# A change to a kernel

A Trainium2 kernel in Tile. Each change is traced through the code before it is run; then its result is given, and at the end why.

## The inputs

From the reference program:

~~~python
D_MODEL = 1024
BATCH = 1
SEQ = 2048
DEPTH = 1
ATTN_HEADS = 4
ATTN_HEAD_DIM = 64
ATTN_V_DIM = 2 * ATTN_HEAD_DIM
ATTN_WIDTH = ATTN_HEADS * ATTN_V_DIM
QK_COLS = ATTN_HEADS * 2 * ATTN_HEAD_DIM
Q_BLOCK = 128
CONV_CHANNELS = D_MODEL // 2
CONV_WIDTH = 31
N_BRANCHES = 2
IN_COLS = 2 * QK_COLS + ATTN_WIDTH + 2 * CONV_CHANNELS + N_BRANCHES * D_MODEL
N_GROUPS = 4
EXPERTS_PER_GROUP = 8
N_EXPERTS = N_GROUPS * EXPERTS_PER_GROUP
EXPERT_FF = D_MODEL // 2
TOP_K = 2
MOE_BLOCK = 128
PLE_DIM = 256
EPS = 1e-6
kernel_name = "hybrid_diffattn_conformer_hmoe_block"
~~~

The reference program's inputs, by name, type and shape:

~~~text
x: float32 [1, 2048, 1024]
p: float32 [1, 1, 2048, 256]
norm_mix: float32 [1, 1024]
w_in: float32 [1, 1024, 4608]
b_conv_in: float32 [1, 1024]
b_gate: float32 [1, 2048]
q_norm: float32 [1, 2, 64]
k_norm: float32 [1, 2, 64]
lambda_q1: float32 [1, 64]
lambda_k1: float32 [1, 64]
lambda_q2: float32 [1, 64]
lambda_k2: float32 [1, 64]
subln: float32 [1, 128]
w_attn_out: float32 [1, 512, 1024]
conv_w: float32 [1, 31, 512]
conv_b: float32 [1, 512]
conv_ln_g: float32 [1, 512]
conv_ln_b: float32 [1, 512]
w_conv_out: float32 [1, 512, 1024]
b_conv_out: float32 [1, 1024]
w_o: float32 [1, 1024, 1024]
norm_ffn: float32 [1, 1024]
w_router_group: float32 [1, 1024, 4]
b_router_group: float32 [1, 4]
w_router_expert: float32 [1, 1024, 32]
b_router_expert: float32 [1, 32]
w1: float32 [1, 32, 1024, 512]
w3: float32 [1, 32, 1024, 512]
w2: float32 [1, 32, 512, 1024]
norm_ple: float32 [1, 1024]
w_ple_gate: float32 [1, 1024, 1024]
b_ple_gate: float32 [1, 1024]
w_ple_proj: float32 [1, 256, 1024]
~~~

## The kernel

This version passes the check below. Parts that the changes do not touch are left out, as marked.

~~~python
import math
from contextlib import ExitStack
import numpy as np
import concourse.bass as bass
import concourse.tile as tile
from concourse import mybir
F32 = mybir.dt.float32
F32R = mybir.dt.float32r
BF16 = mybir.dt.bfloat16
I32 = mybir.dt.int32
AF = mybir.ActivationFunctionType
ALU = mybir.AluOpType
AX = mybir.AxisListType
PSUM = bass.MemoryType.PSUM
DRAM = bass.MemoryType.DRAM
P = 128
S = 2048
D = 1024
NT = S // P
NK = D // P
H = 4
HD = 64
# ... lines 23 to 26 left out
NE = 32
NG = 4
EPG = 8
FF = 512
HALF = 1024
HT = HALF // P
NBLK = S // P
GATES_LATE = 12
PR_BUFS = 11
QK_AFTER = 10
LN_AFTER = (4, 9)
LOGITS_AFTER = 2
# ... lines 39 to 58 stand in the diff
    ("g_mix", 8), ("b_ca", 4), ("b_cg", 4), ("b_gate", 16), ("qg", 1), ("kg", 1), ("subln", 1),
    ("conv_w", 4 * CW), ("conv_b", 4), ("ln_g", 4), ("ln_b", 4), ("b_co", 8), ("g_ffn", 8),
):
    PV[_n] = (_o, _o + _w)
    _o += _w
NPV = _o
def f32(ap):
# ... lines 66 to 73 stand in the diff
        self.stop = stop
    def split(self, hi, lo, x, lo_eng=None):
        nc = self.nc
        nc.scalar.activation(hi, x, AF.Copy)
        (lo_eng or nc.vector).tensor_tensor(lo, x, f32(hi), ALU.subtract)
    def mm3(self, ps, lh, ll, rh, rl, start, stop):
        nc = self.nc
        nc.tensor.matmul(ps, lh, rh, start=start, stop=False)
        nc.tensor.matmul(ps, lh, rl, start=False, stop=False)
        nc.tensor.matmul(ps, ll, rh, start=False, stop=stop)
# ... lines 84 to 86 left out
    def build(self):
        tc, nc = self.tc, self.nc
        with ExitStack() as ctx:
            cp = ctx.enter_context(tc.tile_pool(name="const", bufs=1, reuse_waits="tile"))
            self.dr = ctx.enter_context(tc.tile_pool(name="scratch", bufs=1, space=DRAM, reuse_waits="tile"))
            self.consts(cp)
            dr = self.dr
            self.QH = dr.tile([H, P, S], F32R, name="QH")
            self.QL = dr.tile([H, P, S], F32R, name="QL")
            self.KH = dr.tile([H, P, S], F32R, name="KH")
            self.KL = dr.tile([H, P, S], F32R, name="KL")
            self.V = dr.tile([H, P, NT, 2, P], F32R, name="V")
            self.G = dr.tile([16, P, S], F32, name="G")
            self.AT = dr.tile([4, P, S], F32, name="AT")
            self.HD = dr.tile([S, D], F32, name="HD")
            self.T = dr.tile([S + PADS, D], F32, name="T")
            self.PJ = dr.tile([S // 2, D], F32, name="PJ")
            self.Y = dr.tile([2 * (S + PADS), D], F32, name="Y")
            self.ctx = ctx
            self.CT = dr.tile([4, P, S], F32, name="CT")
            with ExitStack() as uctx:
                self.up = uctx.enter_context(tc.tile_pool(name="u", bufs=1, reuse_waits="tile"))
                self.mix()
                self.attn()
            for st in ("keep", "merge", "moe", "ple"):
                if self.stop == st:
                    break
                getattr(self, st)()
    def keep(self):
        cp = self.ctx.enter_context(self.tc.tile_pool(name="keep", bufs=1, reuse_waits="tile"))
        self.gl = cp.tile([P, NT, NG], F32, name="gl")
        self.nc.vector.memset(self.base, 0.0)
# ... lines 119 to 124 stand in the diff
        cst = cp.tile([P, 4, P], F32, name="cst")
        self.pvt = cp.tile([P, NPV], F32, name="pvt")
        self.bc = cp.tile([P, 36 + 4 * HD], F32, name="bc")
        self.tokm = cp.tile([P, 2 * NT + 1], F32, name="tokm")
        self.maskb = cp.tile([P, P], BF16, name="maskb")
        self.identb = cp.tile([P, P], BF16, name="identb")
        self.trib = cp.tile([P, P], BF16, name="trib")
        self.ident = cst[:, 0, :]
# ... lines 133 to 137 left out
        self.onesb = cp.tile([P, P], BF16, name="onesb")
        nc.vector.memset(self.onesb, 1.0)
        self.st = cp.tile([P, H, NT], F32, name="st")
        self.neglam = cp.tile([P, 1], F32, name="neglam")
        self.s0 = cp.tile([P, H, NT], F32, name="s0")
        self.ones1 = cp.tile([P, 1], F32, name="ones1")
        nc.vector.memset(self.ones1, 1.0)
        self.eps = cp.tile([P, 1], F32, name="eps")
        nc.vector.memset(self.eps, EPS)
        self.qg8 = cp.tile([P, 1], F32, name="qg8")
        nc.scalar.activation(self.neglam, self.ones1, AF.Sqrt)
        def late():
            nc.sync.dma_start(cst, A["cst"])
            nc.sync.dma_start(self.pvt, A["pv"])
# ... lines 152 to 155 left out
            nc.gpsimd.dma_start(self.bc, A["bc"])
            nc.gpsimd.dma_start(self.tokm, A["tokm"])
        self.late_consts = late
    def rstd(self, pool, ss, shape, n, tag, bufs=None):
# ... lines 160 to 164 left out
    def mix(self):
        tc, nc, A = self.tc, self.nc, self.A
        with ExitStack() as ctx:
            sp = ctx.enter_context(tc.tile_pool(name="sp", bufs=2, reuse_waits="tile"))
            cvp = ctx.enter_context(tc.tile_pool(name="cv", bufs=1, reuse_waits="tile"))
            wp = ctx.enter_context(tc.tile_pool(name="w", bufs=4, reuse_waits="tile"))
            px = ctx.enter_context(tc.tile_pool(name="px", bufs=4, space=PSUM, reuse_waits="tile"))
            pp = ctx.enter_context(tc.tile_pool(name="pp", bufs=4, space=PSUM, reuse_waits="tile"))
# ... lines 173 to 176 left out
            def gate_weights(j):
                tiles = [wp.tile([P, 4, 384], dt, name=n, tag=n, bufs=b) for n, dt, b in (("wraw", F32, 2), ("wh", F32R, 4), ("wl", F32R, 4))]
                return self.gate_weights(j, [t.rearrange("p a b -> p (a b)")[:, :1024] for t in tiles])
            def weights(src, cols, parts=(0, 1), lo_eng=None):
                hs, ls = [], []
                for q in parts:
                    raw = wp.tile([P, 4, 384], F32, name="wraw", tag="wraw", bufs=2)[:, :, :cols]
                    nc.sync.dma_start(raw, src[q])
                    wh = wp.tile([P, 4, 384], F32R, name="wh", tag="wh")[:, :, :cols]
                    wl = wp.tile([P, 4, 384], F32R, name="wl", tag="wl")[:, :, :cols]
                    self.split(wh, wl, raw, lo_eng)
                    hs += [wh[:, i, :] for i in range(4)]
                    ls += [wl[:, i, :] for i in range(4)]
                return hs, ls
            steps = [("u", 0, 0), ("u", 0, 1)]
            for hf in range(2):
# ... lines 193 to 195 left out
                if hf == 0:
                    last = [[("gate", hf, j, (n,)) for j in range(ng - 3, ng)] for n in range(2)]
                    gates = gates[:-3] + last[0] + [("u", 1, 0)] + last[1] + [("u", 1, 1)]
# ... lines 199 to 204 left out
            held = {}
            def fetch(st):
                kind, hf, j, _ = st
                if st[:3] not in held:
                    if kind == "head":
                        w = weights(A["wqkv"][j], 384)
                    else:
                        w = gate_weights(j) if kind == "gate" else weights(A["wc"][j], 256)
                    held[st[:3]] = w
                return held[st[:3]]
            u, nu, w, self.taps, self.todo = None, ([[] for _ in range(NK)], [[] for _ in range(NK)]), None, [], []
            for i, st in enumerate(steps):
                if st[0] == "u":
                    raw, also = None, ()
                    if i == 0:
                        co = cvp.tile([P, 4, HALF], F32, name="co", tag="co")
                        raw = [co[:, q, :].rearrange("p (k t) -> p k t", k=2) for q in range(4)]
                        first = []
                        also = [self.late_consts]
                        also += [lambda q=q: first.append(weights(A["wc"][0], 256, (q,), nc.gpsimd)) for q in range(2)]
                    got = self.mix_u(st[1] * HALF, st[2], raw, also)
# ... lines 226 to 232 left out
                t0 = hf * HALF
# ... lines 234 to 239 left out
                nxt = [x for x in steps[i + 1 : i + 3] if x[0] != "u"]
# ... lines 241 to 266 left out
    def after(self, us, f):
# ... lines 268 to 273 left out
        for _, f in due:
# ... lines 275 to 282 left out
    def mix_u(self, t0, n, raw=None, also=()):
        nc, A, sp, px = self.nc, self.A, self.sp, self.px
        uh, ul = ([self.up.tile([P, 512], F32R, name=f"{x}{k}{n}", tag=f"{x}{k}{n}") for k in range(NK)] for x in ("uh", "ul"))
        a = t0 + n * 512
        src = A["xT"].rearrange("(k p) t -> p k t", p=P)
        ss = sp.tile([P, 4], F32, name="ss", tag="ss")
        for t in range(4):
            xt = sp.tile([P, D], F32, name="xt", tag=("qk", "vt")[t % 2])
            nc.sync.dma_start(xt, A["x"][a + t * P : a + (t + 1) * P, :])
            nc.scalar.activation(xt, xt, AF.Square, accum_out=ss[:, t : t + 1])
        xs = []
# ... lines 294 to 302 left out
        R = px.tile([P, 512], F32, name="R", tag="px")
# ... lines 304 to 310 left out
        ps = self.pp.tile([P, 512], F32, name="ps", tag="ps")
# ... lines 312 to 342 left out
    def gate_weights(self, j, tiles, lo_eng=None):
        raw, wh, wl = tiles
# ... lines 345 to 347 left out
    def mix_gate(self, j, t0, w, u, ns=(0, 1)):
# ... lines 349 to 357 left out
        (wh, wl), (uh, ul) = w, u
# ... lines 359 to 363 left out
                ps = self.pp.tile([P, 512], F32, name="ps", tag="ps")[:, :384]
# ... lines 365 to 386 left out
    def mix_qk(self, h, qn, c0):
# ... lines 388 to 394 left out
        for ps, gain, DH, DL in ((tq, self.qg8, self.QH, self.QL), (tk, self.pv("kg"), self.KH, self.KL)):
            hi = sp.tile([P, 512], F32R, name="qhi", tag="qhi")
            lo = sp.tile([P, 512], F32R, name="qlo", tag="qlo")
# ... lines 398 to 401 left out
    def mix_ln(self, co, t0, n):
        nc, gp, px = self.nc, self.gp, self.px
        c = [co[:, j, n * 512 : (n + 1) * 512] for j in range(4)]
        def total(parts):
            acc = gp.tile([P, 512], F32, name="lnacc", tag="lnacc", bufs=2)
            nc.gpsimd.tensor_tensor(acc, parts(0), parts(1), ALU.add)
            for j in (2, 3):
                nc.gpsimd.tensor_tensor(acc, acc, parts(j), ALU.add)
            return acc
# ... lines 411 to 431 left out
    def attn(self):
        tc, nc = self.tc, self.nc
        with ExitStack() as ctx:
            kp = ctx.enter_context(tc.tile_pool(name="kv", bufs=2, reuse_waits="tile"))
            sp = ctx.enter_context(tc.tile_pool(name="asp", bufs=2, reuse_waits="tile"))
            self.pS = ctx.enter_context(tc.tile_pool(name="pS", bufs=ATTN_PSUM[0], space=PSUM, reuse_waits="tile"))
            self.pO = ctx.enter_context(tc.tile_pool(name="pO", bufs=ATTN_PSUM[1], space=PSUM, reuse_waits="tile"))
            self.pT = ctx.enter_context(tc.tile_pool(name="pT", bufs=ATTN_PSUM[2], space=PSUM, reuse_waits="tile"))
            self.pp = ctx.enter_context(tc.tile_pool(name="pG", bufs=ATTN_PSUM[3], space=PSUM, reuse_waits="tile"))
# ... lines 441 to 446 left out
            groups = [(h, g) for h in range(H) for g in range(NT // 2)]
            def probs(h, g):
                if g == 0:
                    self.Kt = []
                    for m in range(2):
                        ms = slice(m * HD, (m + 1) * HD)
# ... lines 453 to 467 left out
            for n, hg in enumerate(groups):
# ... lines 469 to 480 left out
                last = pr
# ... lines 482 to 486 left out
    def attn_probs(self, h, g, Qt, Kt):
# ... lines 488 to 494 left out
        for qi in range(2):
# ... lines 496 to 499 left out
            for m in range(2):
# ... lines 501 to 506 left out
                for c, w in enumerate(ws):
                    n = max(w, 256)
                    last = c == nch - 1
# ... lines 510 to 551 left out
    def attn_out(self, h, g, prs, Vt):
# ... lines 553 to 555 left out
        for b in range(g + 1):
            tp = self.pT.tile([P, 2, 256], F32, name="tp", tag="tp")
            for j in range(2):
                for qi in range(2):
                    kt = 2 * b + j
                    src = prs[qi][kt // 4][0][:, 0, kt % 4 * P : (kt % 4 + 1) * P] if kt <= 2 * g + qi else self.zero
# ... lines 562 to 576 left out
    def merge(self):
        tc, nc, A = self.tc, self.nc, self.A
        with ExitStack() as ctx:
            mp = ctx.enter_context(tc.tile_pool(name="mm", bufs=1, reuse_waits="tile"))
            self.wp = ctx.enter_context(tc.tile_pool(name="mw", bufs=MERGE_W[1], reuse_waits="tile"))
            self.raws = MERGE_W[0]
            sp = ctx.enter_context(tc.tile_pool(name="msp", bufs=2, reuse_waits="tile"))
            pp = ctx.enter_context(tc.tile_pool(name="mpp", bufs=3, space=PSUM, reuse_waits="tile"))
            px = ctx.enter_context(tc.tile_pool(name="mpx", bufs=2, space=PSUM, reuse_waits="tile"))
            pr = ctx.enter_context(tc.tile_pool(name="mpr", bufs=1, space=PSUM, reuse_waits="tile"))
# ... lines 587 to 602 left out
            def branch(src, q, tag):
                hi = mp.tile([P, 2048], F32R, name=tag + "h", tag=tag + "h").rearrange("p (j c) -> p j c", j=4)
                lo = mp.tile([P, 2048], F32R, name=tag + "l", tag=tag + "l").rearrange("p (j c) -> p j c", j=4)
                for j in range(4):
                    raw = sp.tile([P, 512], F32, name="braw", tag="braw", bufs=3)
                    nc.sync.dma_start(raw, src[j, :, q * 512 : (q + 1) * 512])
                    if tag == "ba":
                        R = px.tile([P, 512], F32, name="aR", tag="tps")
# ... lines 611 to 634 left out
            for q in range(4):
# ... lines 636 to 639 left out
                for j in range(NK):
# ... lines 641 to 651 left out
                    wh, wl = (x.rearrange("p (m k c) -> p m k c", m=2, k=4) for x in ready.pop(0))
# ... lines 653 to 666 left out
                for cc in range(4):
# ... lines 668 to 670 left out
                    for t in range(4):
                        ps = pp.tile([P, 512], F32, name="mps", tag="mps")[:, :256]
                        ts = slice(t * P, (t + 1) * P)
                        for k in range(NK):
                            wh, wl = w[k // 4]
# ... lines 676 to 691 left out
    def wait(self, x, after):
        self.tc.add_manual_dep(x.ins, after.ins.name, mybir.DependencyInfo(mybir.DependencyClass.Sync, mybir.DependencyReason.DATA))
# ... lines 694 to 700 left out
    def logits(self, cc, t, hq, lp):
        nc, sp = self.nc, self.sp
        ps = self.px.tile([P, 512], F32, name="tps", tag="tps")
# ... lines 704 to 708 left out
        def products():
            for i in range(4):
                k = cc * 2 + i % 2
                first, last = cc == 0 and t == 0 and i == 0, cc == 3 and t == 2 and i == 3
                nc.tensor.matmul(lp[:, t + i // 2, :], hT[:, i * P : (i + 1) * P], self.wr[:, k, :], start=first, stop=last)
# ... lines 714 to 730 left out
    def route(self, q, L):
        nc, sp = self.nc, self.sp
        V = nc.vector
        n = 0
        def new(*shape, dt=F32):
            nonlocal n
            n += 1
            return sp.tile([P, *shape], dt, name=f"r{n}", tag=f"r{n}", bufs=1)
        def bc(ap, shape, axis):
            return ap.unsqueeze(axis).to_broadcast([P, *shape])
        def first(vals, top, k):
# ... lines 742 to 745 left out
            V.tensor_reduce(i, c, AX.X, ALU.min)
# ... lines 747 to 750 left out
        V.tensor_reduce(gmax, gl, AX.X, ALU.max)
        og = first(gl, gmax, NG)
        V.tensor_tensor(self.gl[:, q * 4 : q * 4 + 4, :], gl, bc(gmax, (4, NG), 2), ALU.subtract)
        es, ev, ev2 = new(4, NG, EPG), new(4, EPG), new(4, EPG)
        V.tensor_tensor(es, el, bc(og, (4, NG, EPG), 3), ALU.mult)
        V.tensor_reduce(ev, es.rearrange("p t g e -> p t e g"), AX.X, ALU.add)
        V.tensor_reduce(m1, ev, AX.X, ALU.max)
        o1 = first(ev, m1, EPG)
        V.scalar_tensor_tensor(ev2, o1, -1e30, ev, ALU.mult, ALU.add)
        V.tensor_reduce(m2, ev2, AX.X, ALU.max)
        o2 = first(ev2, m2, EPG)
        E = []
        for o in (o1, o2):
            e = new(4, NG, EPG)
            V.tensor_tensor(e, bc(og, (4, NG, EPG), 3), bc(o, (4, NG, EPG), 2), ALU.mult)
            E.append(e.rearrange("p t g e -> p t (g e)"))
        Sb = new(4, NE, dt=BF16)
# ... lines 768 to 773 left out
        code = new(4, NE)
        V.tensor_tensor(code, pre[:, :4, :], bc(self.base, (4, NE), 1), ALU.add)
        V.tensor_tensor(self.base, pre[:, 4, :], self.base, ALU.add)
        V.scalar_tensor_tensor(code, code, float(NE), bc(self.iota[:, :NE], (4, NE), 1), ALU.mult, ALU.add)
        ck = new(4, 2)
        for k in range(2):
            tmp = new(4, NE)
            V.tensor_tensor(tmp, E[k], code, ALU.mult)
            V.tensor_reduce(ck[:, :, k], tmp, AX.X, ALU.add)
        ci, mi, bi, mf, bf = (new(4, 2, dt=dt) for dt in (I32, I32, I32, F32, F32))
# ... lines 784 to 790 left out
        for t in range(4):
            for k in range(2):
# ... lines 793 to 795 left out
                ob = sp.tile([P, NBLK * NE], F32R, name="ob", tag="ob")
                V.tensor_scalar(ob, self.rc[:, : NBLK * NE], bf[:, t, k : k + 1], self.tokm[:, i : i + 1], ALU.is_equal, ALU.mult)
                nc.tensor.matmul(self.tab, oh, ob, start=i == 0, stop=i == 2 * NT - 1)
    def pick(self):
        nc, sp = self.nc, self.sp
        V = nc.vector
        N = NBLK * NE
        diag, own32, me = self.rc[:, N : N + P], self.rc[:, N + P : N + P + NE], self.rc[:, N + P + NE : N + P + NE + 1]
        def new(name, *shape, dt=F32):
            return sp.tile([P, *shape], dt, name=name, tag="k" + name, bufs=1)
        tab = sp.tile([P, N], F32, name="tabs", tag="ob")
        V.tensor_copy(tab, self.tab)
        vals, tmp = new("vals", 3), new("tmp", NE)
        V.tensor_copy(vals[:, 0:1], me)
        V.tensor_tensor(tmp, self.base, own32, ALU.mult)
        V.tensor_reduce(vals[:, 1:2], tmp, AX.X, ALU.add)
        row, mine, rank, slot, half = new("row", NE), new("mine", 1), new("rank", 1), new("slot", 1), new("half", 1)
        V.scalar_tensor_tensor(row, self.base, -float(NE), self.iota[:, :NE], ALU.mult, ALU.add)
        V.memset(row[:, :1], -1e6)
        V.tensor_tensor(tmp, row, own32, ALU.mult)
        V.tensor_reduce(mine, tmp, AX.X, ALU.add)
        V.tensor_scalar(tmp, row, mine, None, ALU.is_lt)
        V.tensor_reduce(rank, tmp, AX.X, ALU.add)
        V.tensor_scalar(slot, rank, -4.0, 2.0 * NE - 1, ALU.mult, ALU.add)
        V.tensor_single_scalar(half, rank, NE / 2.0, ALU.is_ge)
        V.tensor_tensor(slot, slot, half, ALU.mult)
        V.scalar_tensor_tensor(slot, rank, 2.0, slot, ALU.mult, ALU.add)
        own, bd = new("own", NE), new("bd", 4, NE)
        V.tensor_scalar(own, self.iota[:, :NE], slot, None, ALU.is_equal)
        V.tensor_tensor(bd, own.unsqueeze(1).to_broadcast([P, 4, NE]), diag.rearrange("p (j s) -> p j s", j=4), ALU.mult)
        nb = new("nb", 1, dt=I32)
        V.tensor_scalar_add(half, vals[:, 1:2], float(P - 1))
        V.tensor_copy(nb, half)
# ... lines 829 to 831 left out
        for g in range(4):
            nc.tensor.transpose(tp[:, g * P : (g + 1) * P], tab[:, g * P : (g + 1) * P], self.ident)
        turned = sp.tile([P, N], F32, name="turned", tag="hT")
        V.tensor_copy(turned, tp)
        dp = self.px.tile([P, N], F32, name="dps", tag="tps")
        for g in range(4):
            nc.tensor.matmul(dp[:, g * P : (g + 1) * P], turned[:, g * P : (g + 1) * P], bd.rearrange("p j s -> p (j s)"), start=g == 0, stop=g == 3)
        free = sp.tile([P, N], F32, name="free", tag="hT")
        V.tensor_scalar(free, dp, 0.0, self.tokm[:, 2 * NT :], ALU.is_ge, ALU.mult)
        V.scalar_tensor_tensor(self.dst, dp, 2.0 * S, free, ALU.add, ALU.add)
        V.tensor_single_scalar(self.idx, self.dst, 1, ALU.arith_shift_right)
# ... lines 843 to 849 stand in the diff
            for k in range(2):
                a = t % 4 * 256 + k * P
                (ph, pl), (wh, wl) = pt[t % 8 // 4], w[k]
                ks, ns = slice(a, a + P), slice(n * 512, (n + 1) * 512)
                self.mm3(ps, ph[:, ks], pl[:, ks], wh[:, ns], wl[:, ns], k == 0, k == 1)
            self.nc.scalar.copy(o[:, n * 512 : (n + 1) * 512], ps)
    def project(self, parts):
        for t, tag in zip(range(0, 8, 2), ("bch", "bcl") * 2):
            o = self.mp.tile([P, 2, D], F32, name="pj", tag=tag)
            for i in range(2):
                self.projected(t + i, parts[2:], parts[:2], self.pp, "mps", o[:, i, :])
            self.nc.gpsimd.dma_start(self.PJ[t * P : (t + 2) * P, :].rearrange("(i p) d -> p i d", p=P), o)
    def moe(self):
        tc, nc, A = self.tc, self.nc, self.A
        ET = mybir.EngineType
        ctx = self.ctx
        self.wp = ctx.enter_context(tc.tile_pool(name="ew", bufs=MOE_W[1], reuse_waits="tile"))
        self.raws = MOE_W[0]
# ... lines 868 to 967 stand in the diff
        return c
    def unit(self, src, lo_eng=None, after=None):
        nc = self.nc
        raw = self.wp.tile([P, 1024], F32, name="eraw", tag="eraw", bufs=self.raws)
        load = nc.sync.dma_start(raw, src)
        if after:
            self.wait(load, after)
        wh = self.wp.tile([P, 1024], F32R, name="ewh", tag="ewh")
        wl = self.wp.tile([P, 1024], F32R, name="ewl", tag="ewl")
        self.split(wh, wl, raw, lo_eng)
        return wh, wl
    def gather(self, idx, xs=None):
        if xs is None:
            xs = self.xp.tile([P, D], F32, name="xs", tag="xs")
        self.gathered = self.nc.gpsimd.indirect_dma_start(
# ... lines 983 to 1009 stand in the diff
        self.nc.tensor.matmul(ps[:FEW], x[:, :FEW], w[1], start=False, stop=False)
        if not start:
            self.nc.tensor.matmul(ps, x, w[0], start=False, stop=stop)
    def total(self, into, ps):
# ... lines 1014 to 1057 stand in the diff
            if few:
# ... lines 1059 to 1094 stand in the diff
        e = self.ep.tile([P, NT, NG + 1], F32, name="we", tag="we", bufs=1)
        den, e2 = self.ep.tile([P, NT], F32, name="den", tag="den", bufs=1), e[:, :, NG]
        m1, m2 = (self.tops[:, i, :] for i in range(1, 3))
        V.tensor_copy(e[:, :, :NG], self.gl)
        V.tensor_tensor(e2, m2, m1, ALU.subtract)
        nc.scalar.activation(e, e, AF.Exp)
        V.tensor_reduce(den, e[:, :, :NG], AX.X, ALU.add)
        V.scalar_tensor_tensor(self.wt[:, :, 1], e2, 1.0, den, ALU.add, ALU.mult)
        V.reciprocal(self.wt[:, :, 0], self.wt[:, :, 1])
        V.tensor_tensor(self.wt[:, :, 1], e2, self.wt[:, :, 0], ALU.mult)
    def ple(self):
        nc, A, ep = self.nc, self.A, self.ep
        w = self.last[NE]
        wpp, pt, wg = w[:2], w[2:4], (w[4:8], w[8:])
        big = lambda name, tag, **k: self.wp.tile([P, D], F32, name=name, tag=tag, **k)
        gb = [big(f"gb{i}", "eraw", bufs=self.raws) for i in range(2)]
        for i in range(2):
            nc.sync.dma_start(gb[i], A["gbple"][i])
        self.weights()
        order = [*range(8, NT), *range(8)]
        pj, h2, xt = {}, {}, {}
        def projection(i):
# ... lines 1117 to 1119 left out
            pj[t] = big("pj", "eraw", bufs=self.raws)
            if t < 8:
                nc.sync.dma_start(pj[t], self.PJ[t * P : (t + 1) * P, :])
            else:
                self.projected(t, pt, wpp, self.ed, "ed", pj[t])
        def combined(i):
# ... lines 1126 to 1128 left out
            a = t * P
            h = h2[t] = big("h2", "ewh")
            nc.sync.dma_start(h, self.HD[a : a + P, :])
            for k in range(2):
                ys = big("ys", "ewl")
                nc.sync.dma_start(ys, self.Y[:, :].rearrange("(s k) d -> s k d", k=2)[a : a + P, k, :])
                nc.vector.scalar_tensor_tensor(h, ys, self.wt[:, t, k : k + 1], h, ALU.mult, ALU.add)
            hn = ep.tile([P, D], F32, name="hn", tag="y")
            ss = ep.tile([P, 1], F32, name="pss", tag="pss")
# ... lines 1138 to 1144 stand in the diff
        for i, t in enumerate(order):
            x = xt[t]
            sg = self.xp.tile([P, D], F32, name="psg", tag="xs")
            for c in range(2):
# ... lines 1149 to 1155 stand in the diff
                if c == 0:
                    combined(i + 1)
            projection(i + AHEAD)
            nc.vector.tensor_tensor(sg, sg, pj[t], ALU.mult)
            nc.gpsimd.tensor_tensor(sg, sg, h2[t], ALU.add)
            nc.scalar.dma_start(self.out[t * P : (t + 1) * P, :], sg)
def layout(inputs):
    a = {k: np.asarray(v)[0] for k, v in inputs.items()}
# ... lines 1164 to 1168 left out
    def pc(v):
        return v.reshape(-1, P).T
# ... lines 1171 to 1182 left out
    we, wc = a["w_attn_out"].reshape(4, P, NK, P), a["w_conv_out"].reshape(4, P, NK, P)
    w13 = np.stack([a["w1"], a["w3"]], 1).reshape(NE, 2, 4, 2, P, 2, 256)
    out = {
        "tokm": np.concatenate([
            (np.arange(2 * S, dtype=np.float32) - 2 * S).reshape(NT, P, 2).transpose(1, 0, 2).reshape(P, -1), i[:, None],
        ], 1),
        "wac": np.stack([we, wc]).transpose(3, 2, 0, 1, 4).reshape(NK, P, 1024),
        "wo": a["w_o"].reshape(2, 4, P, 4, 256).transpose(3, 0, 2, 1, 4).reshape(NK, P, 1024),
        "g_ffn": bcast(a["norm_ffn"]),
        "wr": np.concatenate([a["w_router_group"], a["w_router_expert"]], 1).reshape(NK, P, 36).transpose(1, 0, 2),
        "we": np.concatenate([
            w13.transpose(0, 5, 2, 4, 3, 1, 6).reshape(NE, 8, P, 1024), a["w2"].reshape(NE, 4, P, D),
        ], 1),
        "wpg": a["w_ple_gate"].reshape(4, 2, P, 2, 512).transpose(3, 0, 2, 1, 4).reshape(2, 4, P, 1024),
        "wpp": a["w_ple_proj"].reshape(2, P, D).transpose(1, 0, 2).reshape(P, 2 * D),
        "gbple": np.stack([bcast(a["norm_ple"]), bcast(a["b_ple_gate"])]),
        "pT": a["p"][0].reshape(2, 8, P, 2, P).transpose(0, 4, 1, 3, 2).reshape(2, P, 2048),
        "rc": np.concatenate([
            np.broadcast_to(np.arange(NBLK * NE), (P, NBLK * NE)), np.kron(np.eye(4), np.ones((NE, NE))),
# ... lines 1202 to 1204 left out
        "x": x, "xT": f(x.T), "pv": f(pv), "cst": f(cst),
        "wqkv": np.stack([cols((h * P, P), (512 + h * P, P), (1024 + h * P, P)) for h in range(H)]),
        "wc": np.stack([cols((1536 + j * P, P), (2048 + j * P, P)) for j in range(4)]),
        "wg": a["w_in"][:, 2560:].reshape(NK, P, 16, P).transpose(2, 1, 0, 3).reshape(16, P, D),
    }
    return {k: f(v) for k, v in out.items()}
def body(tc, A, out, stop=None):
    k = K(tc, A, out, stop)
    k.build()
    return k
def kernel(**inputs):
# ... lines 1216 to 1219 left out
    A = {k[3:]: nc.dram_tensor(k, v.shape, mybir.dt.from_np(v.dtype), kind="ExternalInput").ap() for k, v in arrays.items()}
    out = nc.dram_tensor("out", (S, D), F32, kind="ExternalOutput").ap()
    with tile.TileContext(nc) as tc:
        body(tc, A, out)
    r = run_bass_kernel_spmd(nc, [arrays], core_ids=[0])
    return r.results[0]["out"].reshape(1, S, D)
~~~

## The check

Each version is built for the chip and then run in the instruction-level simulator with its race detector on. The run must end, and the outputs must be finite and agree with the reference within bounds. A version can fail by a data race, a semaphore race, a deadlock, NaN or inf, wrong values, a read of memory that it has not written, or a refusal by the build. The simulator fills memory that was never written with NaN and refuses most reads of bytes that still belong to an earlier tile. Tile gives a tile its slot at its first write; tiles of one tag take their slots in the order in which the code first writes them, while other ready work may be reordered; a deadlock over slots is found when the kernel is built.

## Change 1, to the kernel above

~~~diff
--- before.py
+++ after.py
@@ -39,20 +39,20 @@
 MERGE_W = (2, 5)
 AHEAD = 6
 EARLY = 4
-MOE_W = (9, 15)
-POOL_UNITS = (2, 6, 10)
-PULLS = (1, 1, 1, 2, 3, 2, 2)
+MOE_W = (9, 14)
 PADS = 64
 U_POOL = (2, 1)
 FEW = 64
-HALF_FEW = 5
-XT1_AT = 0
+FULL, PART = P, FEW
+PLAN = [[FULL, FULL], [FULL, FULL, PART]] + [[FULL, FULL]] * 3 + [[FULL, PART]] * 11 + [[FULL]] * 9 + [[PART]] * 7
+SLOTS = [PLAN[s // 2 if s % 2 == 0 else NE - 1 - s // 2] for s in range(NE)]
 ATTN_PSUM = (4, 1, 2, 1)
 COMMON = 2
 GATE_LO = "gpsimd"
 AT_ENG = "scalar"
 LATE_FIRST = 0
 LEAD = (2, 200)
+UNIT_US = 1.25
 PV = {}
 _o = 0
 for _n, _w in (
@@ -66,8 +66,6 @@
     return ap.bitcast(F32)
 def halves(x):
     return [x[:, :1024], x[:, 1024:]]
-def AGAIN(nc, out, ps, sb):
-    nc.gpsimd.tensor_copy(out, sb)
 class K:
     def __init__(self, tc, A, out, stop=None):
         self.tc, self.nc, self.A, self.out = tc, tc.nc, A, out
@@ -119,6 +117,7 @@
         self.dst = cp.tile([P, NBLK * NE], I32, name="dst")
         self.idx = cp.tile([P, NBLK * NE], I32, name="idx")
         self.slots = cp.tile([1, 3, NE], I32, name="slots")
+        self.over = cp.tile([1, 1], I32, name="over")
         self.xp = self.ctx.enter_context(self.tc.tile_pool(name="xp", bufs=2, reuse_waits="tile"))
     def consts(self, cp):
         nc, A = self.nc, self.A
@@ -843,7 +842,15 @@
         vp = self.pr.tile([P, 5, NE], F32, name="vp", tag="pre")
         for c in range(3):
             nc.tensor.matmul(vp[:1, c, :], vals[:NE, c : c + 1], own[:NE, :], start=c == 0, stop=c == 2)
-        V.tensor_copy(self.slots, vp[:1, :3, :])
+        V.tensor_copy(self.slots[:, :2, :], vp[:1, :2, :])
+        caps, again, over = new("caps", NE), new("again", NE), new("over", 1)
+        for e in range(NE):
+            V.memset(caps[:1, e : e + 1], float(sum(SLOTS[e])))
+        V.tensor_tensor(again[:1], vp[:1, 1, :], caps[:1], ALU.is_gt)
+        V.tensor_tensor(again[:1], again[:1], vp[:1, 2, :], ALU.mult)
+        V.tensor_copy(self.slots[:, 2, :], again[:1])
+        V.tensor_reduce(over[:1], again[:1], AX.X, ALU.max)
+        V.tensor_copy(self.over, over[:1])
     def projected(self, t, pt, w, pool, tag, o):
         for n in range(2):
             ps = pool.tile([P, 512], F32, name="pps", tag=tag)
@@ -868,100 +875,194 @@
         self.ep = ctx.enter_context(tc.tile_pool(name="ep", bufs=2, reuse_waits="tile"))
         self.eu = ctx.enter_context(tc.tile_pool(name="eu", bufs=2, space=PSUM, reuse_waits="tile"))
         self.et = ctx.enter_context(tc.tile_pool(name="et", bufs=2, space=PSUM, reuse_waits="tile"))
-        self.ed = ctx.enter_context(tc.tile_pool(name="ed", bufs=2, space=PSUM, reuse_waits="tile"))
-        engines = [ET.PE, ET.Activation, ET.DVE, ET.Pool, ET.SP]
+        self.ed = ctx.enter_context(tc.tile_pool(name="ed", bufs=4, space=PSUM, reuse_waits="tile"))
+        self.engines = [ET.PE, ET.Activation, ET.DVE, ET.Pool, ET.SP]
         col = lambda t, e, b: t[:, b * NE + e : b * NE + e + 1]
-        val = lambda i, e, lo, hi, eng=engines: nc.values_load(self.slots[0:1, i, e : e + 1], engines=eng, min_val=lo, max_val=hi)
-        def rows(e, b):
-            return self.gather(col(self.idx, e, b)) if e < NE else None
-        W, src = {}, []
+        W, src, last = {}, [], {}
         self.last = W
-        def pull(n, after=None):
-            for _ in range(n):
-                i = sum(len(w) for w in W.values())
-                e, c = i // 12, i % 12
-                if e > NE:
-                    return
-                if c == 0:
-                    W[e] = []
-                    if e == NE:
-                        src[:] = halves(A["wpp"]) + halves(A["pT"][1]) + [A["wpg"][c, i] for c in range(2) for i in range(4)]
-                    elif e:
-                        i = val(0, e, 0, NE - 1, [ET.SP])
-                        src[:] = [A["we"][bass.ds(i, 1), c] for c in range(12)]
+        pe, dve, pulled = 0.0, 0.0, 0
+        def pull(after=None):
+            nonlocal pulled, dve
+            e, c = pulled // 12, pulled % 12
+            if c == 0:
+                W[e] = []
+                if e == NE:
+                    src[:] = halves(A["wpp"]) + halves(A["pT"][1]) + [A["wpg"][c, i] for c in range(2) for i in range(4)]
+                elif e:
+                    i = nc.values_load(self.slots[0:1, 0, e : e + 1], engines=[ET.SP], min_val=0, max_val=NE - 1)
+                    src[:] = [A["we"][bass.ds(i, 1), c] for c in range(12)]
+                else:
+                    src[:] = [A["we"][0, c] for c in range(12)]
+            W[e].append(self.unit(src[c], None, after))
+            pulled += 1
+            dve = max(dve, pe) + UNIT_US
+        def did(us):
+            nonlocal pe
+            pe += us
+            while dve <= pe and pulled < 12 * NE + 12 and (pulled < MOE_W[1] or pulled - MOE_W[1] in last):
+                pull()
+        def small(us):
+            nonlocal dve
+            dve = max(dve, pe) + us
+        class Job:
+            def __init__(j, k, e, b, few, ends):
+                j.k, j.e, j.b, j.few, j.ends = k, e, b, few, ends
+                j.R = slice(0, FEW if few else P)
+                j.done = False
+        def rows(k):
+            if k < len(jobs) and jobs[k].x is None:
+                j = jobs[k]
+                j.x = self.xp.tile([P, D], F32, name="xs", tag="xs")[j.R]
+                self.gather(col(self.idx, j.e, j.b)[j.R], j.x)
+        def X(j):
+            if j is None or j.done:
+                return
+            j.done = True
+            j.xt = self.turned(j.x, j.few)
+            rows(j.k + 2)
+            small(0.64 if j.few else 1.28)
+            did(0.5 if j.few else 0.87)
+        def U(j, f, g):
+            while pulled <= 12 * j.e + 4 * f + 2 * g + 1:
+                pull()
+            w = W[j.e]
+            if g == 0:
+                j.u = self.eu.tile([P, 512], F32, name="ups", tag="eu")
+            if j.few:
+                self.products_few(w, j.xt, f, j.u, g)
+            else:
+                for i in range(2):
+                    self.products(w, j.xt, f, j.u, g, i)
+            if j.ends:
+                for c in range(2):
+                    last[12 * j.e + 4 * f + 2 * g + c] = True
+            if g == 1:
+                j.h = self.gated(j.u, j.few)
+                small(1.1 if j.few else 0.4)
+            did(1.82 if j.few else 2.72)
+        def T(j):
+            j.ht = self.turn(j.h, j.few)
+            small(0.4)
+            did(0.2)
+        def DN(j, f):
+            while pulled <= 12 * j.e + 8 + 2 * f + 1:
+                pull()
+            if f == 0:
+                j.yd = [self.ed.tile([P, 512], F32, name="yd", tag="ed") for _ in range(2)]
+            y = self.ep.tile([P, D], F32, name="y", tag="y") if f else None
+            for n in range(2):
+                self.down(W[j.e], j.yd, f, n, j.ht, j.few)
+                if f:
+                    yn = y[j.R, n * 512 : (n + 1) * 512]
+                    if j.few:
+                        self.total(yn, j.yd[n])
+                        small(0.68)
                     else:
-                        src[:] = [A["we"][0, c] for c in range(12)]
-                W[e].append(self.unit(src[c], nc.gpsimd if c in POOL_UNITS else nc.vector, after))
-        def many(e, w, n, xt, fill):
-            g = self.ep.tile([P, D], F32, name="g", tag="y")
-            self.gather(col(self.idx, e, 2), g)
-            self.block(w, xt, col(self.dst, e, 1), fill)
-            with tc.If(n > 2 * P):
-                self.turned(g, True, xt[3])
-                with tc.If(n > 2 * P + FEW) as full:
-                    self.block(w, xt, col(self.dst, e, 2), y=g)
-                    with tc.If(n > 3 * P):
-                        with tc.For_i(3, val(2, e, 0, NBLK), 1) as i:
-                            b = i * NE + e
-                            self.gather(self.column(self.idx, b, "ix"), g)
-                            self.block(w, self.turned(g, True, xt[3]), self.column(self.dst, b, "dx"), y=g)
-                with full.Else():
-                    self.block(w, xt, col(self.dst, e, 2), y=g, few=True)
+                        nc.scalar.copy(yn, j.yd[n])
+                if n and j.ends:
+                    for c in range(2):
+                        last[12 * j.e + 8 + 2 * f + c] = True
+                did(0.91 if j.few else 1.36)
+            if f:
+                self.scatter(y, col(self.dst, j.e, j.b), j.R)
+        jobs, groups = [], []
+        for e, plan in enumerate(SLOTS):
+            new = []
+            for b, n in enumerate(plan):
+                new.append(Job(len(jobs), e, b, n == PART, False))
+                new[-1].x = None
+                jobs.append(new[-1])
+            new = [new[:2], new[2:]] if len(new) > 2 else [new]
+            new[-1][-1].ends = True
+            groups += new
+        for j, x in zip(jobs, self.first):
+            j.x = x
         self.ctx.enter_context(tc.manual_schedule(engines={ET.SP}))
-        xt, xt1 = (self.turned(x, more=i == 1) for i, x in enumerate(self.first))
-        pull(EARLY)
-        pull(12 - EARLY, self.gathered)
-        xs0 = rows(1, 0)
-        with tc.manual_schedule(engines=set(engines)):
-            for e in range(NE):
-                w = W[e]
-                h0 = self.gated(self.raised(w, xt, 0, self.ups("eu")), "hd")
-                u1 = self.ups("eu")
-                fill = lambda i: self.products(w, xt, 1, u1, 0, i)
-                pull(PULLS[0])
-                n = val(1, e, 0, S)
-                with tc.If(n > P) as more:
-                    if e % 2:
+        with tc.manual_schedule(engines=set(self.engines)):
+            X(jobs[0])
+            X(jobs[1])
+            for _ in range(EARLY):
+                pull()
+            for _ in range(EARLY, 12):
+                pull(self.gathered)
+            held = lambda: None
+            for i, g in enumerate(groups):
+                nxt = groups[i + 1][0] if i + 1 < len(groups) else None
+                a = g[0]
+                X(a)
+                U(a, 0, 0)
+                held()
+                held = lambda: None
+                if len(g) == 2:
+                    b = g[1]
+                    X(b)
+                    U(a, 0, 1)
+                    U(b, 0, 0)
+                    T(a)
+                    a0 = a.ht
+                    U(b, 0, 1)
+                    U(a, 1, 0)
+                    T(b)
+                    b0 = b.ht
+                    U(a, 1, 1)
+                    a.ht = a0
+                    DN(a, 0)
+                    U(b, 1, 0)
+                    T(a)
+                    U(b, 1, 1)
+                    b.ht = b0
+                    DN(b, 0)
+                    X(nxt)
+                    T(b)
+                    DN(a, 1)
+                    DN(b, 1)
+                else:
+                    U(a, 0, 1)
+                    if nxt and not (a.few and nxt.few):
+                        X(nxt)
+                    U(a, 1, 0)
+                    T(a)
+                    U(a, 1, 1)
+                    DN(a, 0)
+                    X(nxt)
+                    T(a)
+                    held = lambda a=a: DN(a, 1)
+            held()
+            while pulled < 12 * NE + 12:
+                pull()
+            self.rest()
+    def rest(self):
+        tc, nc, A, engines = self.tc, self.nc, self.A, self.engines
+        ET = mybir.EngineType
+        some = nc.values_load(self.over[0:1, 0:1], engines=engines, min_val=0, max_val=NBLK)
+        with tc.If(some > 0):
+            with tc.For_i(0, NE, 1) as e:
+                n = nc.values_load(self.slots[0:1, 2, bass.ds(e, 1)], engines=engines, min_val=0, max_val=NBLK)
+                with tc.If(n > 0):
+                    i = nc.values_load(self.slots[0:1, 0, bass.ds(e, 1)], engines=[ET.SP], min_val=0, max_val=NE - 1)
+                    with tc.For_i(0, n, 1) as b:
                         x = self.ep.tile([P, D], F32, name="g", tag="y")
-                        xt1 = self.turned(self.gather(col(self.idx, e, 1), x), more=True)
-                    with tc.If(n > P + FEW) as full:
-                        many(e, w, n, xt1, fill)
-                    with full.Else():
-                        self.block(w, xt1, col(self.dst, e, 1), fill, few=True)
-                with more.Else():
-                    for i in range(2):
-                        fill(i)
-                def also(at):
-                    nonlocal xt1
-                    if e % 2 and e + 1 < NE and at == XT1_AT:
-                        xt1 = self.turned(xs1, more=True)
-                def between(n):
-                    pull(PULLS[5 + n])
-                    if n == 0:
-                        also(3)
-                t0 = self.turn(h0, self.halves())
-                pull(PULLS[1])
-                self.products(w, xt, 1, u1, 1, 0)
-                also(0)
-                self.products(w, xt, 1, u1, 1, 1)
-                h1 = self.gated(u1, "hd")
-                pull(PULLS[2])
-                yd = self.yds()
-                self.down(w, yd, 0, 0, t0)
-                also(1)
-                t1 = self.turn(h1, self.halves())
-                pull(PULLS[3])
-                self.down(w, yd, 0, 1, t0)
-                if e + 1 < NE:
-                    xt = self.turned(xs0)
-                also(2)
-                xs0 = rows(e + 2, 0)
-                if e % 2 == 0:
-                    xs1 = rows(e + 2, 1)
-                pull(PULLS[4])
-                self.lowered(w, yd, t1, col(self.dst, e, 0), pull=between)
-                if e == 0:
-                    pull(MOE_W[1] - 12 - PULLS[0])
+                        self.gather(self.column(self.idx, b * NE + e, "ix"), x)
+                        xt = self.turned(x, False)
+                        yd = [self.ed.tile([P, 512], F32, name="yd", tag="ed") for _ in range(2)]
+                        for f in range(2):
+                            u = self.eu.tile([P, 512], F32, name="ups", tag="eu")
+                            for c in range(4):
+                                self.products({4 * f + c: self.unit(A["we"][bass.ds(i, 1), 4 * f + c])}, xt, f, u, c, None)
+                            ht = self.turn(self.gated(u, False), False)
+                            for k in range(2):
+                                wk = self.unit(A["we"][bass.ds(i, 1), 8 + 2 * f + k])
+                                for m in range(2):
+                                    ms = slice(m * 512, (m + 1) * 512)
+                                    self.mm3(yd[m], ht[:, k, :], ht[:, 2 + k, :], wk[0][:, ms], wk[1][:, ms], f + k == 0, f + k == 2)
+                        y = self.ep.tile([P, D], F32, name="y", tag="y")
+                        for m in range(2):
+                            nc.scalar.copy(y[:, m * 512 : (m + 1) * 512], yd[m])
+                        self.scatter(y, self.column(self.dst, b * NE + e, "dx"), slice(0, P))
+    def scatter(self, y, dst, R):
+        self.nc.gpsimd.indirect_dma_start(
+            out=self.Y[:, :], out_offset=bass.IndirectOffsetOnAxis(ap=dst[R], axis=0), in_=y[R], in_offset=None
+        )
     def column(self, t, b, tag):
         c = self.ep.tile([P, 1], I32, name=tag, tag=tag)
         self.nc.gpsimd.tensor_copy(c, t[:, bass.ds(b, 1)])
@@ -983,27 +1084,19 @@
             out=xs, out_offset=None, in_=self.T[:, :], in_offset=bass.IndirectOffsetOnAxis(ap=idx, axis=0)
         )
         return xs
-    def turned(self, x, more=False, into=None):
+    def turned(self, x, few):
         nc = self.nc
-        if into is None:
-            into = self.ep.tile([P, NK, 2 * P + FEW * more], F32R, name="xt", tag="xt" + "m" * more, bufs=1)
-        lo = into[:, :, P + FEW * more :]
-        for g in range(2):
+        n, groups = (FEW, 1) if few else (P, 2)
+        into = self.ep.tile([P, NK, 2 * n], F32R, name="xt", tag="fx" if few else "xt", bufs=1 if few else 2)
+        each = NK // groups
+        for g in range(groups):
             ps = self.et.tile([P, 512], F32, name="tps", tag="et")
-            for k in range(4):
-                c = g * 4 + k
-                nc.tensor.transpose(ps[:, k * P : (k + 1) * P], x[:, c * P : (c + 1) * P], self.ident)
-            s = slice(g * 4, g * 4 + 4)
-            self.split(into[:, s, :P], lo[:, s, :], ps.rearrange("p (k c) -> p k c", k=4))
-            if more:
-                AGAIN(nc, into[:, s, P : P + FEW], ps.rearrange("p (k c) -> p k c", k=4)[:, :, :FEW], into[:, s, :FEW])
-        return into[:, :, :P], lo, into[:, :, P : 2 * P], into
-    def ups(self, tag):
-        return self.eu.tile([P, 512], F32, name="ups", tag=tag)
-    def yds(self):
-        return [self.ed.tile([P, 512], F32, name="yd", tag="ed") for _ in range(2)]
-    def halves(self):
-        return self.ep.tile([P, 4, P], F32R, name="hh", tag="hh")
+            for k in range(each):
+                c = g * each + k
+                nc.tensor.transpose(ps[:, k * n : (k + 1) * n], x[:, c * P : (c + 1) * P], self.ident[:n, :n])
+            s = slice(g * each, (g + 1) * each)
+            self.split(into[:, s, :n], into[:, s, n:], ps.rearrange("p (k c) -> p k c", k=each))
+        return into
     def both(self, ps, x, w, start, stop):
         if start:
             self.nc.tensor.matmul(ps, x, w[0], start=True, stop=False)
@@ -1014,44 +1107,36 @@
         self.nc.scalar.copy(into, ps[FEW:])
         self.nc.vector.tensor_tensor(into, into, ps[:FEW], ALU.add)
     def products(self, w, xt, f, ps, g, i):
+        for k in range(4 * g, 4 * g + 4) if i is not None else (2 * g, 2 * g + 1):
+            wk = [x[:, k % 2 * 512 : (k % 2 + 1) * 512] for x in w[4 * f + k // 2]]
+            if i != 1:
+                self.nc.tensor.matmul(ps, xt[:, k, :P], wk[0], start=k == 0, stop=False)
+                self.nc.tensor.matmul(ps, xt[:, k, :P], wk[1], start=False, stop=False)
+            if i != 0:
+                self.nc.tensor.matmul(ps, xt[:, k, P:], wk[0], start=False, stop=k == NK - 1)
+    def products_few(self, w, xt, f, ps, g):
         for k in range(4 * g, 4 * g + 4):
             wk = [x[:, k % 2 * 512 : (k % 2 + 1) * 512] for x in w[4 * f + k // 2]]
-            if i:
-                self.nc.tensor.matmul(ps, xt[1][:, k, :], wk[0], start=False, stop=k == NK - 1)
-            else:
-                self.nc.tensor.matmul(ps, xt[0][:, k, :], wk[0], start=k == 0, stop=False)
-                self.nc.tensor.matmul(ps, xt[0][:, k, :], wk[1], start=False, stop=False)
-    def raised(self, w, xt, f, ps, half=lambda: None, few=False):
+            self.both(ps, xt[:, k, :], wk, k == 0, k == NK - 1)
+    def gated(self, ps, few):
+        nc, hd, R = self.nc, self.ep.tile([P, 256], F32, name="hd", tag="hd"), slice(0, FEW if few else P)
         if few:
-            for k in range(NK):
-                wk = [x[:, k % 2 * 512 : (k % 2 + 1) * 512] for x in w[4 * f + k // 2]]
-                self.both(ps, xt[2][:, k, :], wk, k == 0, k == NK - 1)
-                if k == HALF_FEW:
-                    half()
-            return ps
-        for g in range(2):
-            for i in range(2):
-                self.products(w, xt, f, ps, g, i)
-            if g == 0:
-                half()
-        return ps
-    def gated(self, ps, tag, t=None):
-        nc, hd, R = self.nc, self.ep.tile([P, 256], F32, name="hd", tag=tag, bufs=1), slice(0, P)
-        if t is not None:
+            t = self.ep.tile([P, 512], F32, name="ft", tag="ft", bufs=1)[R]
             self.total(t, ps)
-            ps, R = t, slice(0, FEW)
+            ps = t
         nc.scalar.activation(hd[R], ps[:, :256], AF.Silu)
         nc.vector.tensor_tensor(hd[R], hd[R], ps[:, 256:], ALU.mult)
         return hd
-    def turn(self, hd, ht, few=False):
+    def turn(self, hd, few):
         n = FEW if few else P
+        ht = self.ep.tile([P, 4, P], F32R, name="hh", tag="hh", bufs=3)
         ps = self.et.tile([P, 512], F32, name="hps", tag="et")[:, : 2 * n]
         for k in range(2):
             self.nc.tensor.transpose(ps[:, k * n : (k + 1) * n], hd[:n, k * P : (k + 1) * P], self.ident[:n, :n])
         hi, lo = (ht[:, :2, :FEW], ht[:, :2, FEW:]) if few else (ht[:, :2], ht[:, 2:])
         self.split(hi, lo, ps.rearrange("p (k c) -> p k c", k=2))
         return ht
-    def down(self, w, yd, f, n, ht, few=False):
+    def down(self, w, yd, f, n, ht, few):
         for k in range(2):
             wk = [x[:, n * 512 : (n + 1) * 512] for x in w[8 + 2 * f + k]]
             start, stop = f == 0 and k == 0, f == 1 and k == 1
@@ -1059,36 +1144,6 @@
                 self.both(yd[n], ht[:, k, :], wk, start, stop)
             else:
                 self.mm3(yd[n], ht[:, k, :], ht[:, 2 + k, :], *wk, start, stop)
-    def lowered(self, w, yd, ht, dst, y=None, pull=lambda n: None, few=False):
-        nc = self.nc
-        if y is None:
-            y = self.ep.tile([P, D], F32, name="y", tag="y")
-        R = slice(0, FEW if few else P)
-        for n in range(2):
-            self.down(w, yd, 1, n, ht, few)
-            yn = y[R, n * 512 : (n + 1) * 512]
-            if few:
-                self.total(yn, yd[n])
-            else:
-                nc.scalar.copy(yn, yd[n])
-            pull(n)
-        nc.gpsimd.indirect_dma_start(
-            out=self.Y[:, :], out_offset=bass.IndirectOffsetOnAxis(ap=dst[R], axis=0), in_=y[R], in_offset=None
-        )
-    def block(self, w, xt, dst, fill=lambda i: None, y=None, few=False):
-        if y is None:
-            y = self.ep.tile([P, D], F32, name="y", tag="y")
-        part = lambda f: y[:FEW, f * 512 : (f + 1) * 512] if few else None
-        t0 = self.halves()
-        h0 = self.gated(self.raised(w, xt, 0, self.ups("ev"), few=few), "he", part(0))
-        h1 = self.gated(self.raised(w, xt, 1, self.ups("ev"), lambda: self.turn(h0, t0, few), few), "he", part(1))
-        yd = self.yds()
-        self.down(w, yd, 0, 0, t0, few)
-        self.down(w, yd, 0, 1, t0, few)
-        fill(0)
-        t1 = self.turn(h1, self.halves(), few)
-        fill(1)
-        self.lowered(w, yd, t1, dst, y, few=few)
     def weights(self):
         nc = self.nc
         V = nc.vector
@@ -1138,7 +1193,7 @@
             nc.scalar.activation(hn, h, AF.Square, accum_out=ss)
             r = self.rstd(ep, ss, [P, 1], D, "p")
             nc.vector.scalar_tensor_tensor(hn, h, r, gb[0], ALU.mult, ALU.mult)
-            xt[t] = self.turned(hn, more=i % 2 == 1)
+            xt[t] = self.turned(hn, False)
         for i in range(AHEAD):
             projection(i)
         combined(0)
@@ -1149,7 +1204,7 @@
                 ps = self.eu.tile([P, 512], F32, name="gps", tag="eu")
                 for k in range(NK):
                     wh, wl = (x[:, k % 2 * 512 : (k % 2 + 1) * 512] for x in wg[c][k // 2])
-                    self.mm3(ps, x[0][:, k, :], x[1][:, k, :], wh, wl, k == 0, k == NK - 1)
+                    self.mm3(ps, x[:, k, :P], x[:, k, P:], wh, wl, k == 0, k == NK - 1)
                 cs = slice(c * 512, (c + 1) * 512)
                 nc.vector.tensor_tensor(sg[:, cs], ps, gb[1][:, cs], ALU.add)
                 nc.scalar.activation(sg[:, cs], sg[:, cs], AF.Sigmoid)
~~~

### Trace

1. Hunks in order.
- Constants: `MOE_W` becomes (9, 14); `PLAN`, `SLOTS`, `UNIT_US` are new. `AGAIN` goes.
- `keep`: new `self.over`, [1,1] I32.
- `pick`: `slots` row 2 is masked by `count > caps`; its maximum goes to `over`.
- `moe`: `ed` grows from 2 to 4 bufs; the `If` tree becomes a static job list; `pull` is driven by `did` and `last`; new `rest` and `scatter`.
- `turned`: tags `xt` (2 bufs) and `fx` (1 buf).
- `products`, `products_few`, `gated` (`hd` 2 bufs, `ft`), `turn` (`hh` 3 bufs); `lowered` and `block` go.
- `ple`: reads the new `xt` layout.

2. PSUM. Before: `eu` held tags `eu` and `ev`, 2 banks each, plus `et` 2 and `ed` 2, 8 banks. Now `eu` 2, `et` 2, `ed` 4, again 8. Pair group on `eu`: a.u0 slot 0, b.u0 slot 1, a.u1 follows `gated` of a.u0 in `U(a,0,1)`, b.u1 follows `gated` of b.u0. On `ed`, a and b hold 4 tiles, all read out by `DN(a,1)` and `DN(b,1)` before the next group writes. A single's held `DN(a,1)` runs before the next `DN(.,0)`. The banks suffice.

3. Plan. `PLAN` has 1+1+3+11+9+7 = 32 entries. Slot 0 is `PLAN[0]`, slot 1 `PLAN[31]` = [PART], slot 2 [FULL, FULL, PART], slot 3 `PLAN[30]` = [PART]. Jobs: 0,1 (e0), 2 (e1, few), 3,4 (e2 pair), 5 (e2, few, single), 6 (e3, few). `rank` to `slot`: rank r<16 gives 2r, otherwise 63-2r; rank 31 gives slot 1, matching `SLOTS`.

4. Weight slots. Unit u is sure of an `ewh`/`ewl` slot once the units up to u-14 are freed. From unit 14 on, `did` pulls only when `pulled - 14 in last`, and `last` is set after the ending job's matmuls are written. The forced loops skip that test. `U(j,0,0)` forces unit 12e+1, which needs 12(e-1)-1, the last unit of e-2. Its reader is `DN(.,1)` of e-2, held at most until the group of e-1, so already written. `U(j,0,1)` forces 12e+3, needing unit 1 of e-1. `DN(j,0)` forces 12e+9, needing unit 7 of e-1; `DN(j,1)` needs unit 9 of e-1. All were read earlier in program order. For e2, units 24..35 stay live across two groups, 12 of 14 slots. The closing loop pulls up to unit 395 after `held()`. No cycle on these tags.

5. `xs`, 2 bufs. `X(j)` transposes `j.x`, then `rows(j.k+2)` gathers into the freed slot: X(0) gathers 2, X(1) gathers 3, X(2) gathers 4. X runs in job order, so each `j.x` is set two calls earlier. For few jobs `j.x` is 64 rows, the index `[j.R]` is 64 rows, and the transposes use `ident[:64,:64]` into 8 x 64 = 512 columns. The tag and writer of `self.first` are in lines left out.

6. `xt`, 2 bufs. In a full pair, `X(nxt)` comes after `U(b,1,1)`, so both tiles have been read. Full single followed by full single: two tiles live. Single followed by pair: `X(b)` comes after the single's last `U`. Two slots cover every case.

7. `fx`, 1 buf. Can two few tiles be live? Singles: job 5 then job 6 are both few, the guard `not (a.few and nxt.few)` skips the early X, and the later `X(nxt)` follows `U(a,1,1)`. Pair [FULL, PART] then few single, e.g. slot 10 = `PLAN[5]`, slot 11 = `PLAN[26]`: `X(nxt)` follows `U(b,1,1)`. Few single then [FULL, PART]: `X(b)` is in the next group, after every `U` of the single. `fx` is always free by then.

8. `hd` and `hh`. Does `T` take the right `j.h`? First `T(a)` follows `U(a,0,1)`, second follows `U(a,1,1)`; `a.ht = a0` keeps the f=0 tile for `DN(a,0)`. `hd`: a.h1 is written after `T(a)` read a.h0; b.h1 after `T(b)` read b.h0. `hh`: a0, b0, then a1 after `DN(a,0)`, b1 after `DN(b,0)`; at most 2 or 3 live. In a single, `DN(a,0)` uses the f=0 `ht` before the second `T(a)`. `gated(few)` reads `ft[:64]` only after `total` wrote it. `total` itself and `both` are unchanged, and `xt[:,k,:]` is hi in 0..63, lo in 64..127, the layout `both` slices with `x[:, :FEW]`.

9. `products`. Static call: k runs 4g..4g+3, i=0 writes hi x wh, hi x wl with `start=k == 0`, i=1 writes lo x wh with stop at k=7. In `rest`, `i is None`, g=c: k=2c,2c+1, key `4*f + k//2` = 4f+c matches the one-entry dict; all three products run. Correct on both paths.

10. `pick`. `caps[:1, e]` is memset for all 32 columns; `again` reads PSUM `vp[:1,1,:]` and then `vp[:1,2,:]`, one PSUM input per instruction, as the Trainium skill, PSUM — Partial Sum Buffer, requires of VectorE. All three rows are written by the matmul loop. `over` is written before `rest` loads it. Overflowing slots are redone whole in `rest`, blocks 0..n-1, overwriting the same `Y` rows; Tile tracks those writes on `self.Y`. Free rows with `dst` = 2S + partition could collide between scatters, all on the same tile.

11. The down projection in `rest`. `mm3(..., f + k == 0, f + k == 2)`: start at (0,0), stop at (1,1); (0,1) and (1,0) give 1, neither. The flags agree with `down`.

12. Slots inside `rest`. `pulled` has reached 396 before `self.rest()`, so the 12 units of `W[NE]` hold 12 of 14 `ewh` and `ewl` slots until `ple` reads them. `rest` calls `self.unit` 12 times per trip on the other 2 slots; each unit is consumed before the next two are written: `products` reads unit c at once, `wk` is read by both m before the next k. Two slots are enough. `raw` has 9. In `ple`, `h2` uses `ewh` and `ys` uses `ewl` with 2 spare slots instead of 3. `combined(0)` takes one `ewh`, `combined(i+1)` at c==0 a second, while `h2[t]` is read at the end of trip i. `AHEAD` = 6 projections of t=8..13 read `pt`; `wpp` stays live until t=15. `h2` needs 2 slots, `ys` tiles are read at once. It fits exactly.

13. Dynamic indices. `bass.ds(e,1)` in `values_load` and `b * NE + e` in `column` combine two loop registers; b<16, e<32 gives at most 511 of 512 columns. `i` is loaded for SP only and used by `nc.sync.dma_start`. `rest` runs inside `manual_schedule` for all engines, with nested `For_i`; the Trainium skill does not say whether that builds.

14. SBUF per partition. Removed: one `ewh`+`ewl` pair 8 KiB, `xtm` 8x320x4 = 10 KiB, `he` 1 KiB. Added: second `xt` 8 KiB, `fx` 4 KiB, `ft` 2 KiB, second `hd` 1 KiB, third `hh` 2 KiB. Net 2 KiB less. In `pick`, three small tiles are added.

15. Weighing. No printed line gives a certain fault: slot orders close on every tag, flags and layouts agree. The riskiest new access is the weight pull into a reused slot, closed by `pulled - MOE_W[1] in last`, with the 2 spare slots in `rest` and `ple` next. A build refusal or slot deadlock there remains possible. The forecast is a pass.

Verdict before the run: it passes the check (chance of passing: 62 in 100).

### Result

The version deadlocked.

~~~text
DeadlockException: Deadlock detected!
Tile ewh_24504 (needed by I-24428, BassTileConditionalBlock from kernel.py::1038) is waiting for a slot of tag 'ewh' (without tag= or offset=, a tile's tag is its name) of pool 'ew' (bufs=14); only 12 of that tag's slots are held (by ewh_24344, ewh_24350, ewh_24356, ewh_24362, ewh_24368, ewh_24374, ewh_24380, ewh_24386, ewh_24392, ewh_24398, ewh_24404, ewh_24410), but this control-flow block can't start until as many are free as its body uses.
If the tiles on a line above must be live at the same time, raise bufs= for their tag or give some of them another tag.
  line 1277, in kernel: with tile.TileContext(nc) as tc:
~~~

## Trying a fix

The message says that the conditional block, the `If` in `rest`, needs more `ewh` slots than are free. Of 14, 12 are held. `while pulled < 12 * NE + 12` has pulled units 384 to 395 before `self.rest()`, and `ple` reads them later, so 2 slots are free. The body calls `self.unit` for 8 raising and 4 lowering units, each a new `ewh` and `ewl` tile. Step 12 counted reuse within the body, but the block claims its slots before it starts. The `self.unit` calls inside `rest` set this off; `ewl` has the same shortage. A repair must bring the body within 2 slots per tag. Rewriting one pair of tiles does that, keeping the early pulls for `ple` and adding no SBUF.

~~~diff
--- before.py
+++ after.py
@@ -1045,12 +1045,13 @@
                         self.gather(self.column(self.idx, b * NE + e, "ix"), x)
                         xt = self.turned(x, False)
+                        pair = [self.wp.tile([P, 1024], F32R, name=s, tag=s) for s in ("ewh", "ewl")]
                         yd = [self.ed.tile([P, 512], F32, name="yd", tag="ed") for _ in range(2)]
                         for f in range(2):
                             u = self.eu.tile([P, 512], F32, name="ups", tag="eu")
                             for c in range(4):
-                                self.products({4 * f + c: self.unit(A["we"][bass.ds(i, 1), 4 * f + c])}, xt, f, u, c, None)
+                                self.products({4 * f + c: self.unit(A["we"][bass.ds(i, 1), 4 * f + c], into=pair)}, xt, f, u, c, None)
                             ht = self.turn(self.gated(u, False), False)
                             for k in range(2):
-                                wk = self.unit(A["we"][bass.ds(i, 1), 8 + 2 * f + k])
+                                wk = self.unit(A["we"][bass.ds(i, 1), 8 + 2 * f + k], into=pair)
                                 for m in range(2):
                                     ms = slice(m * 512, (m + 1) * 512)
@@ -1068,5 +1069,5 @@
         self.nc.gpsimd.tensor_copy(c, t[:, bass.ds(b, 1)])
         return c
-    def unit(self, src, lo_eng=None, after=None):
+    def unit(self, src, lo_eng=None, after=None, into=None):
         nc = self.nc
         raw = self.wp.tile([P, 1024], F32, name="eraw", tag="eraw", bufs=self.raws)
@@ -1074,6 +1075,5 @@
         if after:
             self.wait(load, after)
-        wh = self.wp.tile([P, 1024], F32R, name="ewh", tag="ewh")
-        wl = self.wp.tile([P, 1024], F32R, name="ewl", tag="ewl")
+        wh, wl = into or [self.wp.tile([P, 1024], F32R, name=s, tag=s) for s in ("ewh", "ewl")]
         self.split(wh, wl, raw, lo_eng)
         return wh, wl
~~~

The block now claims one `ewh` and one `ewl` slot, with two of each free beside the 12 held units. Each rewrite of the pair follows the matmuls that read it, and Tile tracks those reads, so values and order stand. The raw tiles still rotate over 9 `eraw` slots, all released once their splits have run. SBUF does not grow. The remaining risk is a fault hidden so far in `ple`, which has two spare slots per tag, or in the nested register-driven loops. Chance of passing: 77 in 100.

The patched version passed the check.

The run confirms that with one `ewh` and one `ewl` tile in the body the build orders the block; it does not show that the block is entered, and no chip ran it. The patch cures the fault for the check but gives up overlap of a unit's split with the previous unit's matmuls. "A repair must" is too strong: freeing held slots would also do. `did` may pull some of units 384 to 395 too.

## Why change 1 failed

The rule comes from the message, not from a skill page: a control-flow block "can't start until as many are free as its body uses". The message does not print that number, but it exceeds the 2 slots left. The block waits for slots that `ple` frees, and `ple` comes after the block.

In the earlier kernel the `pull` calls stood outside the `If` blocks, so no `ewh` tile was allocated inside one. The objection comes from slot allocation at build time.

On a chip. The build stops while the instructions are being ordered, so no program exists and nothing reaches a chip.

The trace in hindsight. Step 12 reached the place and counted correctly: 12 of 14 slots held, 12 `self.unit` calls. It closed with "each unit is consumed before the next two are written" and "Two slots are enough". The first statement is true; the second is false, since it assumed that tiles inside a conditional block rotate through the spare slots as in straight-line code. The printed code showed the difference: all 12 calls sit under `with tc.If(some > 0):`, and the held units have no reader before `ple`. Setting 12 allocations in the body against 2 free slots at entry would have left the question open.

Step 13 questioned the nested `For_i` under `manual_schedule`, not the slots at block entry. Step 15's "slot orders close on every tag" is false for `ewh`, and likely for `ewl`, which has the same counts. Step 4's "No cycle on these tags" holds for the pulls alone; it fails once `rest` takes tiles of the same tags while the units of `W[NE]` are held.

The counts of steps 2, 3, 4 and 14 hold on recount. The trace named no second fault; the 2 spare slots in `ple` also stand in the patched version.

To carry over. When a change allocates tiles inside a control-flow block, such as a `tc.If` body, look, per tag, for tiles held across the block for later readers, and where there are some, compare the tiles that the body allocates with the slots left. Do not count on rotation through those spare slots, because the block starts only when the slots its body uses are free. More allocations than `bufs` are not a fault by themselves: the patched body makes 4 tiles of tag `et`, 2 in `turned` and 1 in each of 2 `turn` calls, on 2 slots, and no `et` tile is held for a later reader.
